# A change to a kernel

A Trainium2 kernel in Tile. Each change is traced through the code before it is run; then its result is given, and at the end why.

## The inputs

From the reference program:

~~~python
D_MODEL = 2048
BATCH = 1
SEQ = 256
DEPTH = 1
N_DIFF_HEADS = 8
DIFF_QK_DIM = 64
DIFF_V_DIM = 2 * DIFF_QK_DIM
N_DSA_HEADS = 8
DSA_HEAD_DIM = 128
N_IDX_HEADS = 16
IDX_DIM = 64
INDEX_TOPK = 256
D_FF = ((8 * D_MODEL // 3 + 255) // 256) * 256
ROPE_THETA = 500000.0
ROPE_FRACTION = 4
Q_BLOCK = 128
ADA_CHUNKS = 6
RMS_EPS = 1e-6
DIFF_Q = N_DIFF_HEADS * 2 * DIFF_QK_DIM
DIFF_K = N_DIFF_HEADS * 2 * DIFF_QK_DIM
DIFF_V = N_DIFF_HEADS * DIFF_V_DIM
DSA_Q = N_DSA_HEADS * DSA_HEAD_DIM
DSA_K = DSA_HEAD_DIM
DSA_V = DSA_HEAD_DIM
IDX_Q = N_IDX_HEADS * IDX_DIM
IDX_K = IDX_DIM
IDX_W = N_IDX_HEADS
PROJ_SIZES = (DIFF_Q, DIFF_K, DIFF_V, DSA_Q, DSA_K, DSA_V, IDX_Q, IDX_K, IDX_W)
PROJ_TOTAL = sum(PROJ_SIZES)
MIX_WIDTH = DIFF_V + N_DSA_HEADS * DSA_HEAD_DIM
kernel_name = "hybrid_diffattn_dsa_swiglu_adaln"
_drawn_inputs = setup_inputs
def setup_inputs(seed: int = 0) -> dict:
    key = jax.random.key(seed)
    ks = jax.random.split(key, 20)
    f32 = jnp.float32
    def nrm(k, shape, scale):
        return jax.random.normal(k, shape, f32) * scale
    def gain(k, shape):
        return 1.0 + 0.05 * jax.random.normal(k, shape, f32)
    x = jax.random.normal(ks[0], (BATCH, SEQ, D_MODEL), f32)
    c = jax.random.normal(ks[1], (BATCH, D_MODEL), f32)
    offset = jax.random.randint(ks[2], (BATCH, 1), 0, 1024, dtype=jnp.int32)
    positions = (jnp.arange(SEQ, dtype=jnp.int32)[None, :] + offset).astype(jnp.int32)
    return {
        "x": x,
        "c": c,
        "positions": positions,
        "w_ada": nrm(ks[3], (DEPTH, D_MODEL, ADA_CHUNKS * D_MODEL), 0.5 * D_MODEL ** -0.5),
        "b_ada": nrm(ks[4], (DEPTH, ADA_CHUNKS * D_MODEL), 0.02),
        "g_attn_pre": gain(ks[5], (DEPTH, D_MODEL)),
        "g_attn_post": gain(ks[6], (DEPTH, D_MODEL)),
        "g_ffn_pre": gain(ks[7], (DEPTH, D_MODEL)),
        "g_ffn_post": gain(ks[8], (DEPTH, D_MODEL)),
        "w_in": nrm(ks[9], (DEPTH, D_MODEL, PROJ_TOTAL), D_MODEL ** -0.5),
        "lambda_q1": nrm(ks[10], (DEPTH, DIFF_QK_DIM), 0.1),
        "lambda_k1": nrm(ks[11], (DEPTH, DIFF_QK_DIM), 0.1),
        "lambda_q2": nrm(ks[12], (DEPTH, DIFF_QK_DIM), 0.1),
        "lambda_k2": nrm(ks[13], (DEPTH, DIFF_QK_DIM), 0.1),
        "g_diff_sub": gain(ks[14], (DEPTH, DIFF_V_DIM)),
        "w_o": nrm(ks[15], (DEPTH, MIX_WIDTH, D_MODEL), MIX_WIDTH ** -0.5),
        "w_gate": nrm(ks[16], (DEPTH, D_MODEL, D_FF), D_MODEL ** -0.5),
        "w_up": nrm(ks[17], (DEPTH, D_MODEL, D_FF), D_MODEL ** -0.5),
        "w_down": nrm(ks[18], (DEPTH, D_FF, D_MODEL), D_FF ** -0.5),
    }
def setup_inputs(seed=0):
    import zlib
    import numpy as np
    out = dict(_drawn_inputs(seed))
    spreads = {}
    factors = {'g_attn_post': 3.584,
     'g_ffn_pre': 2.887,
     'g_ffn_post': 3.92,
     'lambda_q1': 8.0,
     'lambda_q2': 2.864,
     'g_diff_sub': 4.143}
    for name, (base, spread) in spreads.items():
        noise = np.random.default_rng([zlib.crc32(name.encode()), seed]).standard_normal(out[name].shape)
        drawn = base * np.exp(spread * noise) if base else spread * noise
        out[name] = __import__('jax').numpy.asarray(drawn.astype(out[name].dtype))
    for name, factor in factors.items():
        out[name] = (out[name] * factor).astype(out[name].dtype)
    return out
~~~

## The kernel

This version passes the check below.

~~~python
import math
from contextlib import ExitStack, nullcontext
import numpy as np
import concourse.bacc as _bacc
import concourse.bass as bass
import concourse.tile as tile
from concourse import mybir
from concourse.bass_utils import run_bass_kernel_spmd as _run
from concourse.masks import make_identity
from concourse._compat import with_exitstack
F32 = mybir.dt.float32
F32R = mybir.dt.float32r
I32 = mybir.dt.int32
BF16 = mybir.dt.bfloat16
AF = mybir.ActivationFunctionType
ALU = mybir.AluOpType
AX = mybir.AxisListType
PSUM = bass.MemoryType.PSUM
P = 128
S = 256
T = 2
D = 2048
KT = D // P
NPROJ = 5456
DFF = 5632
EPS = 1e-6
NEG = -(2.0 ** 100)
TOPK = min(256, S // 4)
C_DQ, C_DK, C_DV, C_SQ, C_SK, C_SV, C_IQ, C_IK, C_IW = (
    0, 1024, 2048, 3072, 4096, 4224, 4352, 5376, 5440)
LAM_INIT = 0.8 - 0.6 * math.exp(-0.3 * 0)
IDX_SCALE = (16 ** -0.5) * (64 ** -0.5)
INV_FREQ = [float(np.float32(500000.0 ** (-(2 * i) / 32.0))) for i in range(16)]
TWO_PI = 2.0 * math.pi
GROUPS = (1, 1, 2, 4, 8)
GA_DVE = (2, 3)
F_DVE = (2, 3)
A_DVE = ()
X_AT = (512, 1024, 2048)
PIN = True
RATE = (1, 1, 1, 2)
ATT = 1
FRATE = 1
RAW = 6
WB = 3
AHEAD = 3
GF_EVERY = 2
NSPLIT = 4
SIDE = 2
NCOLS = 113
CW1 = 6.28125
CW2 = 0.0019350051879882812
CW3 = TWO_PI - CW1 - CW2
class Packed:
    def __init__(self, flat):
        self.flat, self.at, self.loads = flat, 0, []
    def take(self, k0, nk, c0, n):
        a, self.at = self.at, self.at + P * nk * n
        self.loads.append((a, k0, nk, c0, n))
        return self.flat[a:self.at].rearrange("(p k n) -> p k n", k=nk, n=n)
    def lay_out(self, w):
        o = np.empty(w.size, w.dtype)
        assert self.at == w.size
        for a, k0, nk, c0, n in self.loads:
            v = w[k0 * P:(k0 + nk) * P, c0:c0 + n].reshape(nk, P, n)
            o[a:a + P * nk * n] = v.transpose(1, 0, 2).reshape(-1)
        return o
@with_exitstack
def layer(ctx, tc, x, vecs, positions, w_ada, b_ada, g_attn_post, g_ffn_post, w_in, lambda_q1,
          lambda_k1, lambda_q2, lambda_k2, w_o, w_gate, w_up, w_down, out):
    nc = tc.nc
    PE, DVE, ACT, POOL, SP = nc.tensor, nc.vector, nc.scalar, nc.gpsimd, nc.sync
    uid = [0]
    def nm(s):
        uid[0] += 1
        return f"{s}{uid[0]}"
    const = ctx.enter_context(tc.tile_pool(name="const", bufs=1))
    wp = ctx.enter_context(tc.tile_pool(name="wp", bufs=1))
    big = ctx.enter_context(tc.tile_pool(name="big", bufs=1))
    mmp = ctx.enter_context(tc.tile_pool(name="mmp", bufs=4, space=PSUM))
    trp = ctx.enter_context(tc.tile_pool(name="trp", bufs=3, space=PSUM))
    adp = ctx.enter_context(tc.tile_pool(name="adp", bufs=1, space=PSUM))
    def mm_bank():
        return mmp.tile([P, 512], F32, tag="mm", name=nm("mm"))
    def tr_bank():
        return trp.tile([P, 512], F32, tag="tr", name=nm("tr"))
    def ct(shape, name, dt=F32):
        return const.tile(shape, dt, tag=name, name=name)
    ident = ct([P, P], "ident")
    make_identity(nc, ident)
    ones = ct([P, P], "ones")
    POOL.memset(ones, 1.0)
    nhalf = ct([P, 8], "nhalf")
    POOL.memset(nhalf, -0.5)
    M = ct([P, 384], "mask")
    POOL.memset(M, 0.0)
    for c0 in (0, 256):
        POOL.affine_select(out=M[:, c0:c0 + P], in_=M[:, c0:c0 + P], pattern=[[-1, P]],
                           compare_op=ALU.is_ge, fill=NEG, base=0, channel_multiplier=1)
    warm = ct([P, 1], "warm")
    ACT.activation(warm, nhalf[:, 0:1], AF.Silu)
    sel = ct([P, 2], "sel")
    for i in range(2):
        DVE.tensor_reduce(sel[:, i:i + 1], ident[:, i::32], axis=AX.X, op=ALU.add)
    cols = ct([P, NCOLS], "cols")
    SP.dma_start(cols, vecs)
    pos_i = ct([P, T], "pos_i", I32)
    ACT.dma_start(pos_i, positions[0].rearrange("(t p) -> p t", p=P))
    class Halves:
        def __init__(self, name, nk):
            self.parts = [big.tile([P, nk, S], F32R, tag=f"big{i}", name=nm(name)) for i in range(2)]
        def __getitem__(self, at):
            return self.parts[at[1]][(at[0],) + at[2:]]
    xs = big.tile([P, T, D], F32, tag="big0", name="xs")
    xT = big.tile([P, KT, S], F32, tag="big1", name="xT")
    xd = x[0].rearrange("(t p) d -> p t d", p=P)
    for t in range(T):
        SP.dma_start(xs[:, t], xd[:, t])
    gA, bA, gF, bF = cols[:, 16:32], cols[:, 32:64], cols[:, 64:80], cols[:, 80:112]
    csil = ct([P, KT], "csil")
    ACT.activation(csil, cols[:, 0:16], AF.Silu)
    c33 = ct([P, KT, 33], "c33")
    POOL.memset(c33, 0.0)
    DVE.tensor_copy(c33[:, :, 1], csil)
    def rstd(o, ss, n, width, eng=DVE):
        t_ = const.tile([P, n], F32, tag=f"rs{n}", name=nm("rs"), bufs=2)
        eng.tensor_scalar(t_, ss, 1.0 / width, EPS, op0=ALU.mult, op1=ALU.add)
        POOL.tensor_tensor(o, t_, nhalf[:, :n], op=ALU.pow)
    def wload(rows, k0, nk, c0, n, more=None, pin=False, behind=None):
        raw = wp.tile([P, 2048], F32, tag="raw", name=nm("raw"), bufs=RAW)
        rv = raw[:, :nk * n].rearrange("p (k n) -> p k n", n=n)
        SP.dma_start(rv, rows.take(k0, nk, c0, n))
        parts = {}
        for a in range(0, nk, 2):
            m = min(2, nk - a)
            step = min(n, 1024 // m)
            for b in range(0, n, step):
                w = min(step, n - b)
                home = more[a // 2] if more else None
                if home is not None:
                    hi, lo = home
                else:
                    hi = wp.tile([P, 1024], F32R, tag="whi", name=nm("whi"), bufs=WB)
                    lo = wp.tile([P, 1024], F32R, tag="wlo", name=nm("wlo"), bufs=WB)
                hv = hi[:, :m * w].rearrange("p (k n) -> p k n", n=w)
                lv = lo[:, :m * w].rearrange("p (k n) -> p k n", n=w)
                src = rv[:, a:a + m, b:b + w]
                made = [ACT.activation(hv, src, AF.Copy)]
                with tc.issue_after(behind.ins) if behind is not None and parts else nullcontext():
                    made.append(DVE.tensor_tensor(lv, src, hv.bitcast(F32), op=ALU.subtract))
                if pin:
                    for i in made:
                        tc.keep_in_program_order(i)
                for i in range(m):
                    for q in range(0, w, 512):
                        e = min(q + 512, w)
                        parts[k0 + a + i, (b + q) // 512] = (hv[:, i, q:e], lv[:, i, q:e])
        return parts
    def mm3(ps, L, lk, t, whi, wlo, start, stop, pin=False):
        hi, lo = L[:, 0, lk, t * P:(t + 1) * P], L[:, 1, lk, t * P:(t + 1) * P]
        i = PE.matmul(ps, lhsT=hi, rhs=whi, start=start, stop=False)
        if pin:
            tc.keep_in_program_order(i)
        PE.matmul(ps, lhsT=hi, rhs=wlo, start=False, stop=False)
        PE.matmul(ps, lhsT=lo, rhs=whi, start=False, stop=stop)
    modA = ct([P, 2, KT], "modA")
    modF = ct([P, 2, KT], "modF")
    units, loaded, used, after = [], [0], [0], []
    def ada_block(col0s, n, on_pe, finish, brow=None):
        st = {}
        kk = 2048 // n
        nu = KT // kk
        nb = len(col0s)
        def new_acc(b):
            st["acc", b] = wp.tile([P, 512], F32, tag="aacc", name=nm("aacc"), bufs=2)
        def load(b, u):
            if u == 0 and brow is not None and (b == 0 or not on_pe):
                new_acc(b)
                if not on_pe:
                    POOL.memset(st["acc", b], 0.0)
                SP.dma_start(st["acc", b][0:1], brow)
            raw = wp.tile([P, 2048], F32, tag="raw", name=nm("raw"), bufs=RAW)
            st[b, u] = raw.rearrange("p (k n) -> p k n", n=n)
            SP.dma_start(st[b, u], w_ada.take(u * kk, kk, col0s[b], n))
        def use(b, u):
            if u == 0 and b == 0 and on_pe:
                st["ps"] = adp.tile([P, 512], F32, tag="ad", name=nm("ad"))
            if u == 0 and brow is None and not on_pe:
                new_acc(b)
            for i in range(kk):
                k = u * kk + i
                w = st[b, u][:, i, :]
                if on_pe:
                    j = k % 4
                    extra = brow is not None and j == 0
                    PE.matmul(st["ps"][32 * j:32 * j + 32, :n], lhsT=c33[:, k, 1 - b:33 - b], rhs=w,
                              start=(b == 0 and k < 4), stop=(b == nb - 1 and k >= 12 and not extra),
                              tile_position=(0, 32 * j))
                    continue
                acc = st["acc", b][:, :n]
                if k == 0 and brow is None:
                    DVE.tensor_scalar(acc, w, csil[:, 0:1], None, op0=ALU.mult)
                else:
                    DVE.scalar_tensor_tensor(acc, w, csil[:, k:k + 1], acc, op0=ALU.mult, op1=ALU.add)
            if u == nu - 1 and b == nb - 1:
                if on_pe:
                    if brow is None:
                        new_acc(0)
                    acc = st["acc", 0]
                    if brow is not None:
                        PE.matmul(st["ps"][0:32, :n], lhsT=ident[0:1, 0:32], rhs=acc[0:1, :n],
                                  start=False, stop=True, tile_position=(0, 0))
                    ACT.activation(acc[:, :n], st["ps"][:, :n], AF.Copy)
                    after.append(lambda: finish([acc]))
                else:
                    after.append(lambda: finish([st["acc", b] for b in range(nb)]))
        for b in range(nb):
            for u in range(nu):
                units.append((lambda b=b, u=u: load(b, u), lambda b=b, u=u: use(b, u)))
    def ada_loads():
        while loaded[0] < min(len(units), used[0] + AHEAD):
            units[loaded[0]][0]()
            loaded[0] += 1
    def ada_finish():
        while after:
            after.pop(0)()
    def ada_step(n=1):
        for _ in range(n):
            ada_finish()
            ada_loads()
            if used[0] < len(units):
                units[used[0]][1]()
                used[0] += 1
        ada_loads()
    def ada_until(n):
        if used[0] < n:
            ada_step(n - used[0])
        ada_finish()
    def ada_cols(dst, chunk, bcol, g, col, n, on_pe):
        m, k0 = n // P, col // P
        def finish(accs):
            ps = tr_bank()
            for i in range(m):
                if len(accs) == 1:
                    PE.matmul(ps[:, 2 * i:2 * i + 2], lhsT=accs[0][:, i * P:(i + 1) * P], rhs=sel,
                              start=True, stop=True)
                else:
                    for b in range(2):
                        PE.matmul(ps[:, 2 * i + b:2 * i + b + 1], lhsT=accs[b][:, i * P:(i + 1) * P],
                                  rhs=ones[:, 0:1], start=True, stop=True)
            d = dst[:, :, k0:k0 + m]
            DVE.tensor_tensor(d, ps[:, :2 * m].rearrange("p (m b) -> p b m", b=2),
                              bcol.rearrange("p (b k) -> p b k", b=2)[:, :, k0:k0 + m], op=ALU.add)
            DVE.scalar_tensor_tensor(d[:, 1], d[:, 1], 1.0, g[:, k0:k0 + m], op0=ALU.add, op1=ALU.mult)
        ada_block([chunk * D + col, (chunk + 1) * D + col], n, on_pe, finish)
    def ada_gate(G, chunk, col, on_pe):
        c0 = chunk * D + col
        def finish(accs):
            ps = tr_bank()
            PE.matmul(ps, lhsT=ones, rhs=accs[0], start=True, stop=True)
            DVE.tensor_tensor(G[:, col:col + 512], ps, G[:, col:col + 512], op=ALU.mult)
        ada_block([c0], 512, on_pe, finish, b_ada[0:1, c0:c0 + 512])
    ssx = ct([P, T], "ssx")
    rx = ct([P, T], "rx")
    for t in range(T):
        ACT.activation(xT[:, 8 * t:8 * t + 8], xs[:, t].rearrange("p (k q) -> p k q", q=S), AF.Square, accum_out=ssx[:, t:t + 1])
    rstd(rx, ssx, T, D)
    msx = ct([P, T], "msx")
    DVE.tensor_scalar(msx, ssx, 1.0 / D, EPS, op0=ALU.mult, op1=ALU.add)
    st3 = ct([P, T, 3, 5], "st3")
    POOL.memset(st3, 0.0)
    POOL.memset(st3[:, :, 0, 4:5], EPS)
    def x_tiles(k0):
        for t in range(T):
            xc = xs[:, t, k0 * P:(k0 + 4) * P]
            DVE.tensor_scalar(xc, xc, rx[:, t:t + 1], None, op0=ALU.mult)
            tr = tr_bank()
            for i in range(4):
                PE.transpose(tr[:, i * P:(i + 1) * P], xs[:, t, (k0 + i) * P:(k0 + i + 1) * P], ident)
            ACT.activation(xT[:, k0:k0 + 4, t * P:(t + 1) * P],
                           tr.rearrange("p (k q) -> p k q", k=4), AF.Copy)
    x_tiles(0)
    def make_h(H, src, mod, k, qs=slice(0, S), lk=None, on_act=True):
        lk = k if lk is None else lk
        n = qs.stop - qs.start
        hf = wp.tile([P, S], F32, tag="hf", name=nm("hf"), bufs=2)
        hi, lo = H[:, 0, lk, qs], H[:, 1, lk, qs]
        if on_act:
            ACT.activation(hf[:, :n], src, AF.Identity, bias=mod[:, 0, k:k + 1], scale=mod[:, 1, k:k + 1])
            ACT.activation(hi, hf[:, :n], AF.Copy)
        else:
            ACT.activation(hi, src, AF.Identity, bias=mod[:, 0, k:k + 1], scale=mod[:, 1, k:k + 1])
            DVE.tensor_scalar(hf[:, :n], src, mod[:, 1, k:k + 1], mod[:, 0, k:k + 1],
                              op0=ALU.mult, op1=ALU.add)
        DVE.tensor_tensor(lo, hf[:, :n], hi.bitcast(F32), op=ALU.subtract)
    ph1 = ExitStack()
    pp = ph1.enter_context(tc.tile_pool(name="pp", bufs=1))
    PR = pp.tile([P, T, NPROJ], F32, tag="PR", name="PR")
    Hs = {}
    def group_h(gi, k0, nk):
        if gi % 2:
            H = big.tile([P, 2, max(GROUPS[1::2]), S], F32R, tag="big0", name=nm("h"))
        else:
            H = pp.tile([P, 2, max(GROUPS[0::2]), S], F32R, tag="h0", name=nm("h"))
        for k in range(nk):
            make_h(H, xT[:, k0 + k, :], modA, k0 + k, lk=k)
        Hs[gi] = H
    lam_t = ct([P, 2], "lam_t")
    nlam = ct([P, 1], "nlam")
    def rope(t, c0, heads, d):
        rot = d // 4
        f = rot // 2
        n = heads * rot
        xv = PR[:, t, c0:c0 + heads * d].rearrange("p (h d) -> p h d", d=d)[:, :, :rot] \
            .rearrange("p h (s f) -> p h s f", s=2)
        cst, snt = (cs8, sn8) if f == 8 else (cs, sn)
        m1 = pp.tile([P, P], F32, tag="rp1", name=nm("rp1"), bufs=1)
        m2 = pp.tile([P, P], F32, tag="rp2", name=nm("rp2"), bufs=1)
        v1 = m1[:, :n].rearrange("p (h s f) -> p h s f", s=2, f=f)
        v2 = m2[:, :n].rearrange("p (h s f) -> p h s f", s=2, f=f)
        DVE.tensor_tensor(v1, xv, cst[:, t, None, None, :].to_broadcast([P, heads, 2, f]), op=ALU.mult)
        for s in range(2):
            DVE.tensor_tensor(v2[:, :, s, :], xv[:, :, 1 - s, :],
                               snt[:, t, s, None, :].to_broadcast([P, heads, f]), op=ALU.mult)
        DVE.tensor_tensor(xv, v1, v2, op=ALU.add)
    score = pp.tile([P, 384], F32, tag="score", name="score")
    nsel = pp.tile([P, 384], F32, tag="nsel", name="nsel")
    iwS = pp.tile([P, T, 16], F32, tag="iwS", name="iwS")
    ikT = pp.tile([P, S], F32, tag="ikT", name="ikT")
    skT = pp.tile([P, S], F32, tag="skT", name="skT")
    SEG = (slice(0, 128), slice(128, 384))
    acc_started = [False]
    def idx_keys():
        ik2 = pp.tile([P, T, 2, 64], F32, tag="on", name="ik2", bufs=2)
        tr = tr_bank()
        for t in range(T):
            src = PR[:, t, C_IK:C_IK + 64]
            DVE.tensor_copy(ik2[:, t], src[:, None, :].to_broadcast([P, 2, 64]))
            DVE.tensor_scalar(iwS[:, t], PR[:, t, C_IW:C_IW + 16], IDX_SCALE, None, op0=ALU.mult)
            PE.transpose(tr[:, t * P:(t + 1) * P], ik2[:, t].rearrange("p a b -> p (a b)"), ident)
        DVE.tensor_copy(ikT, tr[:, :S])
    def to_T(dst_cols):
        tr = tr_bank()
        for i, (t, c0) in enumerate(dst_cols):
            PE.transpose(tr[:, i * P:(i + 1) * P], PR[:, t, c0:c0 + P], ident)
        n = len(dst_cols) * P
        o = pp.tile([P, 512], F32, tag="qT", name=nm("qT"), bufs=2)
        ACT.activation(o[:, :n], tr[:, :n], AF.Copy)
        return o
    def idx_pairs(p0):
        st = {}
        def s0():
            st["q"] = to_T([(0, C_IQ + p0 * P), (1, C_IQ + p0 * P),
                            (0, C_IQ + (p0 + 1) * P), (1, C_IQ + (p0 + 1) * P)])
        def pair(j):
            sc = [tr_bank() for _ in range(2)]
            for t in range(T):
                for i in range(2):
                    r = slice(64 * i, 64 * i + 64)
                    PE.matmul(sc[i][:, SEG[t]], lhsT=st["q"][r, (2 * j + t) * P:(2 * j + t + 1) * P],
                              rhs=ikT[r, :P * (t + 1)], start=True, stop=True)
            for i in range(2):
                rl = pp.tile([P, 384], F32, tag="pT", name=nm("rl"), bufs=2)
                ACT.activation(rl, sc[i][:, :384], AF.Relu)
                h = 2 * (p0 + j) + i
                for t in range(T):
                    w = iwS[:, t, h:h + 1]
                    if not acc_started[0]:
                        DVE.tensor_scalar(score[:, SEG[t]], rl[:, SEG[t]], w, None, op0=ALU.mult)
                    else:
                        DVE.scalar_tensor_tensor(score[:, SEG[t]], rl[:, SEG[t]], w,
                                                 score[:, SEG[t]], op0=ALU.mult, op1=ALU.add)
                acc_started[0] = True
        return [s0, lambda: pair(0), lambda: pair(1)]
    jobs, newjobs, active = [], [], []
    def attn_step(admit=1):
        for _ in range(admit):
            if jobs:
                active.append(jobs.pop(0))
        for j in list(active):
            j.pop(0)()
            if not j:
                active.remove(j)
    def top_k():
        m8 = pp.tile([P, T, 8], F32, tag="m8", name="m8")
        def head():
            tr = tr_bank()
            for t in range(T):
                PE.transpose(tr[:, t * P:(t + 1) * P], PR[:, t, C_SK:C_SK + P], ident)
            DVE.tensor_copy(skT, tr[:, :S])
            DVE.tensor_tensor(score, score, M, op=ALU.add)
        def rounds(r0):
            for r in range(r0, r0 + 2):
                for t in range(T):
                    src = (score if r == 0 else nsel)[:, SEG[t]]
                    DVE.max(m8[:, t], src)
                    DVE.match_replace(nsel[:, SEG[t]], m8[:, t], src, NEG)
        def tail():
            DVE.tensor_tensor(nsel, nsel, score, op=ALU.is_equal)
            DVE.tensor_scalar(nsel, nsel, NEG, None, op0=ALU.mult)
        return [head] + [lambda r=r: rounds(r) for r in range(0, TOPK // 8, 2)] + [tail]
    mixT = [None]
    mixed = set()
    def scores(mms):
        sc = [tr_bank() for _ in range(2)]
        for t in range(T):
            for i in range(2):
                l, r = mms(i, t)
                PE.matmul(sc[i][:, SEG[t]], lhsT=l, rhs=r, start=True, stop=True)
        return sc
    def softmax_parts(sc, mask, scale):
        s = pp.tile([P, 2, 384], F32, tag="sc", name=nm("s"), bufs=2)
        mn = pp.tile([P, 2, T], F32, tag="mx", name=nm("mx"), bufs=2)
        l = pp.tile([P, 2, T], F32, tag="l", name=nm("l"), bufs=2)
        for i in range(2):
            for t in range(T):
                DVE.tensor_tensor_reduce(out=s[:, i, SEG[t]], in0=sc[i][:, SEG[t]], in1=mask[:, SEG[t]],
                                         scale=-scale, scalar=2.0 ** 120, op0=ALU.add, op1=ALU.min,
                                         accum_out=mn[:, i, t:t + 1])
            for t in range(T):
                ACT.activation(s[:, i, SEG[t]], s[:, i, SEG[t]], AF.Exp, scale=-1.0,
                               bias=mn[:, i, t:t + 1], accum_out=l[:, i, t:t + 1])
        return s, l
    def p_T(s2d):
        tr = tr_bank()
        for i in range(3):
            PE.transpose(tr[:, i * P:(i + 1) * P], s2d[:, i * P:(i + 1) * P], ident)
        o = pp.tile([P, 384], F32, tag="pT", name=nm("pT"), bufs=2)
        ACT.activation(o, tr[:, :384], AF.Copy)
        return o
    def dsa_pair(j):
        mt = mixT[0]
        c0 = C_SQ + 2 * j * P
        st = {}
        def s0():
            st["q"] = to_T([(0, c0), (1, c0), (0, c0 + P), (1, c0 + P)])
        def s1():
            qT = st["q"]
            sc = scores(lambda i, t: (qT[:, (2 * i + t) * P:(2 * i + t + 1) * P], skT[:, :P * (t + 1)]))
            st["s"], st["l"] = softmax_parts(sc, nsel, 128 ** -0.5)
        def s2():
            s, l = st["s"], st["l"]
            DVE.reciprocal(l, l)
            for i in range(2):
                for t in range(T):
                    ACT.activation(s[:, i, SEG[t]], s[:, i, SEG[t]], AF.Copy, scale=l[:, i, t:t + 1])
            st["p"] = [p_T(s[:, i]) for i in range(2)]
        def s3():
            o = tr_bank()
            v0, v1 = PR[:, 0, C_SV:C_SV + P], PR[:, 1, C_SV:C_SV + P]
            for i in range(2):
                pT, b = st["p"][i], 256 * i
                PE.matmul(o[:, b:b + P], lhsT=v0, rhs=pT[:, 0:128], start=True, stop=True)
                PE.matmul(o[:, b + P:b + 256], lhsT=v0, rhs=pT[:, 128:256], start=True, stop=False)
                PE.matmul(o[:, b + P:b + 256], lhsT=v1, rhs=pT[:, 256:384], start=False, stop=True)
            k = 8 + 2 * j
            ov = o.rearrange("p (k q) -> p k q", k=2)
            ACT.activation(mt[:, 0, k:k + 2, :], ov, AF.Copy)
            DVE.tensor_tensor(mt[:, 1, k:k + 2, :], ov, mt[:, 0, k:k + 2, :].bitcast(F32),
                              op=ALU.subtract)
            mixed.update((k, k + 1))
        return [s0, s1, s2, s3]
    def diff_head(h):
        mt = mixT[0]
        cq, ck, cv = C_DQ + h * P, C_DK + h * P, C_DV + h * P
        st = {}
        def s0():
            st["qk"] = to_T([(0, cq), (1, cq), (0, ck), (1, ck)])
        def s1():
            qk = st["qk"]
            sc = scores(lambda i, t: (qk[64 * i:64 * i + 64, t * P:(t + 1) * P],
                                      qk[64 * i:64 * i + 64, 256:256 + P * (t + 1)]))
            st["s"], st["l"] = softmax_parts(sc, M, 64 ** -0.5)
        def s2():
            s, l = st["s"], st["l"]
            rl = st["rl"] = pp.tile([P, 2, T], F32, tag="rcp", name=nm("rcp"), bufs=4)
            DVE.reciprocal(rl, l)
            w = pp.tile([P, T], F32, tag="w", name=nm("w"), bufs=2)
            DVE.scalar_tensor_tensor(w, l[:, 0, :], nlam, rl[:, 1, :], op0=ALU.mult, op1=ALU.mult)
            for t in range(T):
                DVE.scalar_tensor_tensor(s[:, 0, SEG[t]], s[:, 1, SEG[t]], w[:, t:t + 1],
                                         s[:, 0, SEG[t]], op0=ALU.mult, op1=ALU.add)
            st["a"] = p_T(s[:, 0])
        def s3():
            aT, rl = st["a"], st["rl"]
            v0, v1 = PR[:, 0, cv:cv + P], PR[:, 1, cv:cv + P]
            o = tr_bank()
            PE.matmul(o[:, 0:P], lhsT=aT[:, 0:128], rhs=v0, start=True, stop=True)
            PE.matmul(o[:, P:256], lhsT=aT[:, 128:256], rhs=v0, start=True, stop=False)
            PE.matmul(o[:, P:256], lhsT=aT[:, 256:384], rhs=v1, start=False, stop=True)
            on = st["on"] = pp.tile([P, T, P], F32, tag="on", name=nm("on"), bufs=2)
            ss = pp.tile([P, T], F32, tag="ss", name=nm("ss"), bufs=2)
            for t in range(T):
                ACT.activation(on[:, t], o[:, t * P:(t + 1) * P], AF.Square, scale=rl[:, 0, t:t + 1],
                               accum_out=ss[:, t:t + 1])
            rs = pp.tile([P, T], F32, tag="rsd", name=nm("rsd"), bufs=2)
            rstd(rs, ss, T, P)
            POOL.tensor_tensor(rs, rs, rl[:, 0, :], op=ALU.mult)
            for t in range(T):
                ACT.activation(on[:, t], o[:, t * P:(t + 1) * P], AF.Copy, scale=rs[:, t:t + 1])
        def s4():
            tr = tr_bank()
            for t in range(T):
                PE.transpose(tr[:, t * P:(t + 1) * P], st["on"][:, t], ident)
            ACT.activation(mt[:, 0, h, :], tr[:, :S], AF.Copy, scale=g08)
            DVE.scalar_tensor_tensor(mt[:, 1, h, :], tr[:, :S], g08, mt[:, 0, h, :].bitcast(F32),
                                     op0=ALU.mult, op1=ALU.subtract)
            mixed.add(h)
        return [s0, s1, s2, s3, s4]
    Ga = big.tile([P, D], F32, tag="Ga", name="Ga")
    def attend(ci):
        c0 = ci * 512
        for t in range(T):
            if ci == 10:
                rope(t, C_IQ + 12 * 64, 5, 64)
            elif ci == 9:
                rope(t, C_IQ + 4 * 64, 8, 64)
            elif ci == 8:
                rope(t, C_IQ, 4, 64)
                rope(t, C_SK, 1, 128)
            elif ci in (6, 7):
                rope(t, c0, 4, 128)
            elif ci < 4:
                rope(t, c0, 8, 64)
        if ci == 10:
            idx_keys()
            newjobs.append(idx_pairs(6))
        elif ci == 9:
            newjobs.extend([idx_pairs(2), idx_pairs(4)])
        elif ci == 8:
            newjobs.extend([idx_pairs(0), top_k()])
        elif ci in (6, 7):
            newjobs.extend([dsa_pair(2 * (ci - 6) + j) for j in range(2)])
        elif ci in (2, 3):
            newjobs.extend([diff_head(4 * (ci - 2) + j) for j in range(4)])
    g08 = ct([P, 1], "g08")
    DVE.tensor_scalar(g08, cols[:, 112:113], 1.0 - LAM_INIT, None, op0=ALU.mult)
    invf = ct([P, 16], "invf")
    for i in range(16):
        POOL.memset(invf[:, i:i + 1], INV_FREQ[i])
    posf = ct([P, T], "posf")
    DVE.tensor_copy(posf, pos_i)
    ang = ct([P, T, 16], "ang")
    for t in range(T):
        DVE.tensor_scalar(ang[:, t], invf, posf[:, t:t + 1], None, op0=ALU.mult)
    turn_i = ct([P, T, 16], "turn_i", I32)
    turn = ct([P, T, 16], "turn")
    DVE.tensor_scalar(turn, ang, 1.0 / TWO_PI, None, op0=ALU.mult)
    DVE.tensor_copy(turn_i, turn)
    DVE.tensor_copy(turn, turn_i)
    for cw in (CW1, CW2, CW3):
        DVE.scalar_tensor_tensor(ang, turn, -cw, ang, op0=ALU.mult, op1=ALU.add)
    for sgn in (1.0, -1.0):
        DVE.tensor_scalar(turn, ang, sgn * math.pi, sgn * -TWO_PI,
                          op0=ALU.is_gt if sgn > 0 else ALU.is_lt, op1=ALU.mult)
        DVE.tensor_tensor(ang, ang, turn, op=ALU.add)
    DVE.tensor_scalar(ang, ang, 3.1415925, -3.1415925, op0=ALU.min, op1=ALU.max)
    sn = ct([P, T, 2, 16], "sn")
    cs = ct([P, T, 16], "cs")
    ACT.activation(sn[:, :, 1, :], ang, AF.Sin)
    ACT.activation(cs, ang, AF.Sin, scale=0.5)
    DVE.tensor_scalar(sn[:, :, 0, :], sn[:, :, 1, :], -1.0, None, op0=ALU.mult)
    DVE.tensor_tensor(cs, cs, cs, op=ALU.mult)
    DVE.tensor_scalar(cs, cs, -2.0, 1.0, op0=ALU.mult, op1=ALU.add)
    sn8 = ct([P, T, 2, 8], "sn8")
    cs8 = ct([P, T, 8], "cs8")
    DVE.tensor_copy(sn8.rearrange("p t s f -> p (t s) f"),
                    sn.rearrange("p t s f -> p (t s) f")[:, :, ::2])
    DVE.tensor_copy(cs8, cs[:, :, ::2])
    sizes = GROUPS
    need, k0 = [], 0
    for gi, nk in enumerate(sizes):
        k = k0
        while k < k0 + nk:
            w = next(w for w in (4, 2, 1) if w <= k0 + nk - k)
            ada_cols(modA, 0, bA, gA, k * P, w * P, k not in A_DVE)
            k += w
        need.append(len(units))
        k0 += nk
    order = (0, 2, 4, 10, 9, 8, 1, 3, 5, 6, 7)
    while used[0] < need[0]:
        units[used[0]][0]()
        units[used[0]][1]()
        used[0] += 1
    loaded[0] = used[0]
    ada_finish()
    group_h(0, 0, sizes[0])
    for b in range(4):
        ada_gate(Ga, 2, b * 512, b not in GA_DVE)
    need_ga = len(units)
    for b in range(4):
        ada_cols(modF, 3, bF, gF, b * 512, 512, b not in F_DVE)
        if b == 1:
            need_f1 = len(units)
    need_f2 = len(units)
    k0 = 0
    for gi, nk in enumerate(sizes):
        first, last = gi == 0, gi == len(sizes) - 1
        if last:
            mixT[0] = Halves("mixT", KT)
            tc.keep_in_program_order(SP.dma_start(Ga, g_attn_post[0].partition_broadcast(P)))
        if gi == 2:
            lamv = wp.tile([P, 4, 64], F32, tag="hf", name="lamv", bufs=2)
            for i, lv in enumerate((lambda_q1, lambda_k1, lambda_q2, lambda_k2)):
                tc.keep_in_program_order(SP.dma_start(lamv[:, i, :], lv[0].partition_broadcast(P)))
        if gi == 3:
            for i in range(2):
                DVE.tensor_tensor(lamv[:, 2 * i], lamv[:, 2 * i], lamv[:, 2 * i + 1], op=ALU.mult)
                DVE.tensor_reduce(lam_t[:, i:i + 1], lamv[:, 2 * i], axis=AX.X, op=ALU.add)
            ACT.activation(lam_t, lam_t, AF.Exp)
            DVE.scalar_tensor_tensor(nlam, lam_t[:, 1:2], -LAM_INIT, lam_t[:, 0:1],
                                     op0=ALU.add, op1=ALU.subtract)
        W = {1: 2048, 2: 1024}.get(nk, 512)
        spans = [(c, min(W, NPROJ - c)) for c in range(0, NPROJ, W)]
        if last:
            spans = [(512 * ci, min(512, NPROJ - 512 * ci)) for ci in order]
        blocks = [(si, a) for si in range(len(spans)) for a in range(k0, k0 + nk, 4)]
        ns = len(blocks)
        banks = {}
        for bi, (si, a) in enumerate(blocks):
            s0, sw = spans[si]
            tl = wload(w_in, a, min(4, k0 + nk - a), s0, sw, pin=first and bi == 0 and PIN)
            for b in range(0, sw, 512):
                c0, n = s0 + b, min(512, sw - b)
                if a == k0:
                    banks[c0] = [mm_bank() for _ in range(T)]
                for k in range(a, min(a + 4, k0 + nk)):
                    whi, wlo = tl[k, b // 512]
                    for t in range(T):
                        mm3(banks[c0][t][:, :n], Hs[gi], k - k0, t, whi, wlo, k == k0, k == k0 + nk - 1)
                if a + 4 < k0 + nk:
                    continue
                if first and c0 in X_AT:
                    x_tiles(4 + 4 * X_AT.index(c0))
                for t in range(T):
                    dst = PR[:, t, c0:c0 + n]
                    if first:
                        ACT.activation(dst, banks[c0][t][:, :n], AF.Copy)
                    else:
                        DVE.tensor_tensor(dst, banks[c0][t][:, :n], dst, op=ALU.add)
                if last:
                    attend(c0 // 512)
            if last:
                ada_step(RATE[bi % len(RATE)])
                for _ in range(ATT):
                    attn_step()
                jobs.extend(newjobs)
                newjobs.clear()
            else:
                lo_, hi_ = need[gi], need[gi + 1]
                goal = lo_ + -(-(hi_ - lo_) * (bi + 1) // max(1, ns - 2))
                if used[0] < min(goal, hi_):
                    ada_step(min(goal, hi_) - used[0])
                elif bi == ns - 2:
                    ada_until(hi_)
                    group_h(gi + 1, k0 + nk, sizes[gi + 1])
        k0 += nk
    mt = mixT[0]
    ry = ct([P, T], "ry")
    def post(bank, t, ci, G, ss, dst, prev=None, stay=False):
        cs_ = slice(ci * 512, ci * 512 + 512)
        src = bank
        if prev is not None:
            DVE.tensor_tensor(dst[:, t, cs_], bank, dst[:, t, cs_], op=ALU.add)
            src = dst[:, t, cs_]
        j = tr_bank()
        ACT.activation(j, src, AF.Square, accum_out=ss[:, t, ci:ci + 1])
        DVE.tensor_tensor(bank if stay else dst[:, t, cs_], src, G[:, cs_], op=ALU.mult)
    def post_attn(bank, t, ci):
        cs_ = slice(ci * 512, ci * 512 + 512)
        j = tr_bank()
        ACT.activation(j, bank, AF.Square, scale=D ** -0.5, accum_out=st3[:, t, 0, ci:ci + 1])
        DVE.tensor_tensor(y[:, t, cs_], bank, Ga[:, cs_], op=ALU.mult)
        j2 = ph2.tile([P, 512], F32, tag="sil", name=nm("j2"), bufs=3)
        DVE.tensor_tensor_reduce(out=j2, in0=y[:, t, cs_], in1=x1[:, t, cs_], scale=2.0 / D, scalar=0.0,
                                 op0=ALU.mult, op1=ALU.add, accum_out=st3[:, t, 1, ci:ci + 1])
        ACT.activation(j, y[:, t, cs_], AF.Square, scale=D ** -0.5, accum_out=st3[:, t, 2, ci:ci + 1])
    def tail_pair(rows, L, kbase, nk, cs, banks, side, done):
        blocks = [(a, ci) for a in range(0, nk, 4) for ci in cs]
        for a, ci in blocks[:-3]:
            for (k, _), (whi, wlo) in wload(rows, kbase + a, 4, ci * 512, 512).items():
                for t in range(T):
                    mm3(banks[ci, t], *L(k - kbase), t, whi, wlo, k == kbase, False)
            side()
        spare = [tuple(ph2.tile([P, 1024], F32R, tag=tag, name=nm(tag)) for tag in ("xhi", "xlo"))]
        spare += [tuple(H2[:, i, k:k + 4, :].rearrange("p k q -> p (k q)") for i in range(2)) for k in (8, 12)]
        homes = (None, (None, spare[0]), spare[1:])
        tl = [(ci, wload(rows, kbase + a, 4, ci * 512, 512, homes[i])) for i, (a, ci) in enumerate(blocks[-3:])]
        for t in range(T):
            for ci, ws in tl:
                for (k, _), (whi, wlo) in ws.items():
                    mm3(banks[ci, t], *L(k - kbase), t, whi, wlo, k == kbase, k == kbase + nk - 1,
                        pin=True)
            done[0](t)
        for t in range(T):
            done[1](t)
    def side():
        if used[0] < need_f1 + SIDE:
            ada_step(1)
        for _ in range(ATT):
            attn_step()
    def need_mix(ks):
        while not mixed.issuperset(ks):
            attn_step()
    banks = {(ci, t): mm_bank() for ci in (0, 1) for t in range(T)}
    for a in (0, 4, 8, 12):
        need_mix(range(a, a + 4))
        for ci in (0, 1):
            for (k, _), (whi, wlo) in wload(w_o, a, 4, ci * 512, 512).items():
                for t in range(T):
                    mm3(banks[ci, t], mt, k, t, whi, wlo, k == 0, k == KT - 1)
            side()
    while jobs or active:
        attn_step()
    ph1.close()
    ph2 = ctx.enter_context(tc.tile_pool(name="ph2", bufs=1))
    x1 = ph2.tile([P, T, D], F32, tag="x1", name="x1")
    for t in range(T):
        tc.keep_in_program_order(SP.dma_start(x1[:, t], xd[:, t]))
    y = ph2.tile([P, T, D], F32, tag="y", name="y")
    ada_until(need_ga)
    for ci in (0, 1):
        for t in range(T):
            post_attn(banks[ci, t], t, ci)
    H2 = ph2.tile([P, 2, KT, S], F32R, tag="h2", name="h2")
    sst = ct([P, T], "sst")
    mean = ct([P, T, 3], "mean")
    r1 = ct([P, T], "r1")
    dg = [ph2.tile([P, P], F32, tag=f"dg{t}", name=f"dg{t}") for t in range(T)]
    def h2_tiles(t, k0, k1):
        qs = slice(t * P, (t + 1) * P)
        for k in range(k0, k1, 4):
            tr = tr_bank()
            for i in range(4):
                PE.matmul(tr[:, i * P:(i + 1) * P], lhsT=x1[:, t, (k + i) * P:(k + i + 1) * P],
                          rhs=dg[t], start=True, stop=True)
            for i in range(0, 4, 2):
                hf = wp.tile([P, S], F32, tag="hf", name=nm("hf"), bufs=2)
                for j in range(2):
                    src, kk = tr[:, (i + j) * P:(i + j + 1) * P], k + i + j
                    sc, sh = modF[:, 1, kk:kk + 1], modF[:, 0, kk:kk + 1]
                    if j:
                        ACT.activation(hf[:, P:], src, AF.Identity, bias=sh, scale=sc)
                    else:
                        DVE.tensor_scalar(hf[:, :P], src, sc, sh, op0=ALU.mult, op1=ALU.add)
                hi, lo = (H2[:, h, k + i:k + i + 2, qs] for h in range(2))
                hv = hf.rearrange("p (k q) -> p k q", k=2)
                ACT.activation(hi, hv, AF.Copy)
                made = DVE.tensor_tensor(lo, hv, hi.bitcast(F32), op=ALU.subtract)
                if t == k == i == 0:
                    first_h[0] = made
    def residual(t):
        for ci in (2, 3):
            post_attn(banks[ci, t], t, ci)
        DVE.tensor_reduce(mean[:, t], st3[:, t], axis=AX.X, op=ALU.add)
        rt = ry[:, t:t + 1]
        POOL.tensor_tensor(rt, mean[:, t, 0:1], nhalf[:, 0:1], op=ALU.pow)
        m = mean[:, t, 1:2]
        keep = tc.keep_in_program_order
        keep(DVE.scalar_tensor_tensor(m, mean[:, t, 2:3], rt, m, op0=ALU.mult, op1=ALU.add))
        keep(DVE.scalar_tensor_tensor(m, m, rt, msx[:, t:t + 1], op0=ALU.mult, op1=ALU.add))
        POOL.tensor_tensor(r1[:, t:t + 1], m, nhalf[:, 0:1], op=ALU.pow)
        keep(with_x(t, 0, 512))
        keep(DVE.tensor_scalar(dg[t], ident, r1[:, t:t + 1], None, op0=ALU.mult))
        keep(with_x(t, 512, 512))
    first_h = [None]
    def with_x(t, c, n):
        cs_ = slice(c, c + n)
        return DVE.scalar_tensor_tensor(x1[:, t, cs_], y[:, t, cs_], ry[:, t:t + 1], x1[:, t, cs_],
                                        op0=ALU.mult, op1=ALU.add)
    def first_half(t):
        if t == 0:
            ada_until(need_f1)
        h2_tiles(t, 0, 8)
        tc.keep_in_program_order(with_x(t, 1024, 1024))
    banks = {(ci, t): mm_bank() for ci in (2, 3) for t in range(T)}
    tail_pair(w_o, lambda k: (mt, k), 0, KT, (2, 3), banks, side, (residual, first_half))
    ssf = ct([P, T, 4], "ssf")
    NG = (4, 4, 3)
    fc = 0
    for gi, ng in enumerate(NG):
        gT = Halves("gT", 16)
        def gslot(k):
            return gT, k
        parts = {}
        if gi == 0:
            part = ph2.tile([P, 8, 512], F32, tag="y", name="part")
            part2 = big.tile([P, 4, 512], F32, tag="Ga", name="part2")
            part3 = [ph2.tile([P, T, 512], F32, tag=tag, name="part3" + tag) for tag in ("xhi", "xlo")]
            def part_of(lc, wi, t):
                if lc < 2:
                    return part[:, 4 * lc + 2 * wi + t, :]
                if lc == 2:
                    return part2[:, 2 * wi + t, :]
                return part3[wi][:, t, :]
            for lc in range(NSPLIT):
                for wi, w in enumerate((w_gate, w_up)):
                    banks = [mm_bank() for _ in range(T)]
                    for a in range(0, 8, 4):
                        tl = wload(w, a, 4, lc * 512, 512, behind=None if lc or wi else first_h[0])
                        for t in range(T):
                            for (k, _), (whi, wlo) in tl.items():
                                mm3(banks[t], H2, k, t, whi, wlo, k == 0, k == 7)
                        if used[0] < need_f2:
                            ada_step(min(FRATE, need_f2 - used[0]))
                    for t in range(T):
                        pt = parts[lc, wi, t] = part_of(lc, wi, t)
                        ACT.activation(pt, banks[t], AF.Copy)
            ada_until(need_f2)
            for t in range(T):
                h2_tiles(t, 8, 16)
        for lc in range(ng):
            if fc == NSPLIT - 1:
                Gf = big.tile([P, D], F32, tag="Ga", name="Gf")
                tc.keep_in_program_order(SP.dma_start(Gf, g_ffn_post[0].partition_broadcast(P)))
                for b in range(4):
                    ada_gate(Gf, 5, b * 512, False)
            c0 = fc * 512
            sil = []
            for wi, w in enumerate((w_gate, w_up)):
                banks = [mm_bank() for _ in range(T)]
                first = 8 if (lc, wi, 0) in parts else 0
                for a in range(first, KT, 4):
                    for (k, _), (whi, wlo) in wload(w, a, 4, c0, 512).items():
                        for t in range(T):
                            mm3(banks[t], H2, k, t, whi, wlo, k == first, k == KT - 1)
                    if fc >= NSPLIT - 1 and (a // 4) % GF_EVERY == 0:
                        ada_step()
                for t in range(T):
                    src = banks[t]
                    if first:
                        src = parts[lc, wi, t]
                        DVE.tensor_tensor(src, banks[t], src, op=ALU.add)
                    if wi == 0:
                        s_ = ph2.tile([P, 512], F32, tag="sil", name=nm("sil"), bufs=3)
                        ACT.activation(s_, src, AF.Silu)
                        sil.append(s_)
                    else:
                        DVE.tensor_tensor(sil[t], src, sil[t], op=ALU.mult)
                        tr = tr_bank()
                        for i in range(4):
                            PE.transpose(tr[:, i * P:(i + 1) * P], sil[t][:, i * P:(i + 1) * P], ident)
                        g, k = gslot(4 * lc)
                        qs = slice(t * P, (t + 1) * P)
                        tv = tr.rearrange("p (k q) -> p k q", k=4)
                        ACT.activation(g[:, 0, k:k + 4, qs], tv, AF.Copy)
                        DVE.tensor_tensor(g[:, 1, k:k + 4, qs], tv,
                                          g[:, 0, k:k + 4, qs].bitcast(F32), op=ALU.subtract)
            fc += 1
        if gi == 0:
            ff = ph2.tile([P, T, D], F32, tag="y", name="ff")
        def partial(bank, t, ci):
            dst = ff[:, t, ci * 512:ci * 512 + 512]
            if gi == 0:
                ACT.activation(dst, bank, AF.Copy)
            else:
                DVE.tensor_tensor(dst, bank, dst, op=ALU.add)
        kbase = (fc - ng) * 4
        nk = ng * 4
        last = gi == len(NG) - 1
        for ci in range(2 if last else 4):
            banks = [mm_bank() for _ in range(T)]
            for a in range(0, nk, 4):
                for (k, _), (whi, wlo) in wload(w_down, kbase + a, 4, ci * 512, 512).items():
                    g, gk = gslot(k - kbase)
                    for t in range(T):
                        mm3(banks[t], g, gk, t, whi, wlo, k == kbase, k == kbase + nk - 1)
            for t in range(T):
                if not last:
                    partial(banks[t], t, ci)
                else:
                    post(banks[t], t, ci, Gf, ssf, ff, prev=True)
    od = out[0].rearrange("(t p) d -> p t d", p=P)
    def out_block(t, ci):
        cs_ = slice(ci * 512, ci * 512 + 512)
        DVE.scalar_tensor_tensor(ff[:, t, cs_], banks[ci, t] if ci > 1 else ff[:, t, cs_], ry[:, t:t + 1],
                                 x1[:, t, cs_], op0=ALU.mult, op1=ALU.add)
        SP.dma_start(od[:, t, cs_], ff[:, t, cs_])
    def finish_out(t):
        for ci in (2, 3):
            post(banks[ci, t], t, ci, Gf, ssf, ff, prev=True, stay=True)
            if t:
                out_block(0, ci)
        DVE.tensor_reduce(sst[:, t:t + 1], ssf[:, t], axis=AX.X, op=ALU.add)
        rstd(ry[:, t:t + 1], sst[:, t:t + 1], 1, D)
        for ci in range(4 if t else 2):
            out_block(t, ci)
    banks = {(ci, t): mm_bank() for ci in (2, 3) for t in range(T)}
    tail_pair(w_down, gslot, kbase, nk, (2, 3), banks, lambda: None, (finish_out, lambda t: None))
NAMES = ("x", "vecs", "positions", "w_ada", "b_ada", "g_attn_post", "g_ffn_post", "w_in",
         "lambda_q1", "lambda_k1", "lambda_q2", "lambda_k2", "w_o", "w_gate", "w_up", "w_down")
PACKED = ("w_ada", "w_in", "w_o", "w_gate", "w_up", "w_down")
def kernel(**inputs):
    b = inputs["b_ada"][0]
    rows = [inputs["c"][0], inputs["g_attn_pre"][0], b[:4096], inputs["g_ffn_pre"][0], b[6144:10240],
            inputs["g_diff_sub"][0]]
    inputs["vecs"] = np.concatenate([np.asarray(r) for r in rows]).reshape(NCOLS, P).T
    arrays = {n: np.ascontiguousarray(inputs[n]) for n in NAMES}
    nc = _bacc.Bacc("TRN2", target_bir_lowering=False, num_devices=1)
    args = {}
    for n, a in arrays.items():
        shape = (a.size,) if n in PACKED else a.shape
        ap = nc.dram_tensor(f"in_{n}_dram", shape, mybir.dt.from_np(a.dtype), kind="ExternalInput").ap()
        args[n] = Packed(ap) if n in PACKED else ap
    o = nc.dram_tensor("out_0_dram", (1, S, D), F32, kind="ExternalOutput").ap()
    with tile.TileContext(nc, schedule_with_timeline_sim=True) as tc:
        layer(tc, *args.values(), o)
    for n in PACKED:
        arrays[n] = args[n].lay_out(arrays[n][0])
    r = _run(nc, [{f"in_{n}_dram": a for n, a in arrays.items()}], core_ids=[0])
    return r.results[0]["out_0_dram"]
~~~

## The check

Each version is built for the chip and then run in the instruction-level simulator with its race detector on. The run must end, and the outputs must be finite and agree with the reference within bounds. A version can fail by a data race, a semaphore race, a deadlock, NaN or inf, wrong values, a read of memory that it has not written, or a refusal by the build. The simulator fills memory that was never written with NaN and refuses most reads of bytes that still belong to an earlier tile. Tile gives a tile its slot at its first write; tiles of one tag take their slots in the order in which the code first writes them, while other ready work may be reordered; a deadlock over slots is found when the kernel is built.

## Change 1, to the kernel above

~~~diff
--- before.py
+++ after.py
@@ -33,8 +33,6 @@
 INV_FREQ = [float(np.float32(500000.0 ** (-(2 * i) / 32.0))) for i in range(16)]
 TWO_PI = 2.0 * math.pi
 GROUPS = (1, 1, 2, 4, 8)
-GA_DVE = (2, 3)
-F_DVE = (2, 3)
 A_DVE = ()
 X_AT = (512, 1024, 2048)
 PIN = True
@@ -172,7 +170,7 @@
         nu = KT // kk
         nb = len(col0s)
         def new_acc(b):
-            st["acc", b] = wp.tile([P, 512], F32, tag="aacc", name=nm("aacc"), bufs=2)
+            st["acc", b] = wp.tile([P, max(n, 512)], F32, tag=f"aacc{max(n, 512)}", name=nm("aacc"))
         def load(b, u):
             if u == 0 and brow is not None and (b == 0 or not on_pe):
                 new_acc(b)
@@ -253,13 +251,27 @@
                               bcol.rearrange("p (b k) -> p b k", b=2)[:, :, k0:k0 + m], op=ALU.add)
             DVE.scalar_tensor_tensor(d[:, 1], d[:, 1], 1.0, g[:, k0:k0 + m], op0=ALU.add, op1=ALU.mult)
         ada_block([chunk * D + col, (chunk + 1) * D + col], n, on_pe, finish)
-    def ada_gate(G, chunk, col, on_pe):
+    def ada_gate(G, chunk, col, n, on_pe):
         c0 = chunk * D + col
         def finish(accs):
+            for c in range(0, n, 512):
+                ps = tr_bank()
+                PE.matmul(ps, lhsT=ones, rhs=accs[0][:, c:c + 512], start=True, stop=True)
+                gs = slice(col + c, col + c + 512)
+                DVE.tensor_tensor(G[:, gs], ps, G[:, gs], op=ALU.mult)
+        ada_block([c0], n, on_pe, finish, b_ada[0:1, c0:c0 + n])
+    def ada_half(dst, which, chunk, bcol, g, col):
+        k0 = col // P
+        def finish(accs):
             ps = tr_bank()
-            PE.matmul(ps, lhsT=ones, rhs=accs[0], start=True, stop=True)
-            DVE.tensor_tensor(G[:, col:col + 512], ps, G[:, col:col + 512], op=ALU.mult)
-        ada_block([c0], 512, on_pe, finish, b_ada[0:1, c0:c0 + 512])
+            for i in range(8):
+                PE.matmul(ps[:, i:i + 1], lhsT=accs[0][:, i * P:(i + 1) * P], rhs=ones[:, 0:1],
+                          start=True, stop=True)
+            d = dst[:, which, k0:k0 + 8]
+            DVE.tensor_tensor(d, ps[:, :8], bcol[:, which * KT + k0:which * KT + k0 + 8], op=ALU.add)
+            if which:
+                DVE.scalar_tensor_tensor(d, d, 1.0, g[:, k0:k0 + 8], op0=ALU.add, op1=ALU.mult)
+        ada_block([(chunk + which) * D + col], 1024, False, finish)
     ssx = ct([P, T], "ssx")
     rx = ct([P, T], "rx")
     for t in range(T):
@@ -585,13 +597,15 @@
     loaded[0] = used[0]
     ada_finish()
     group_h(0, 0, sizes[0])
-    for b in range(4):
-        ada_gate(Ga, 2, b * 512, b not in GA_DVE)
+    for b in range(2):
+        ada_gate(Ga, 2, b * 512, 512, True)
+    ada_gate(Ga, 2, 1024, 1024, False)
     need_ga = len(units)
-    for b in range(4):
-        ada_cols(modF, 3, bF, gF, b * 512, 512, b not in F_DVE)
-        if b == 1:
-            need_f1 = len(units)
+    for b in range(2):
+        ada_cols(modF, 3, bF, gF, b * 512, 512, True)
+    need_f1 = len(units)
+    for which in range(2):
+        ada_half(modF, which, 3, bF, gF, 1024)
     need_f2 = len(units)
     k0 = 0
     for gi, nk in enumerate(sizes):
@@ -813,8 +827,8 @@
             if fc == NSPLIT - 1:
                 Gf = big.tile([P, D], F32, tag="Ga", name="Gf")
                 tc.keep_in_program_order(SP.dma_start(Gf, g_ffn_post[0].partition_broadcast(P)))
-                for b in range(4):
-                    ada_gate(Gf, 5, b * 512, False)
+                for b in range(2):
+                    ada_gate(Gf, 5, b * 1024, 1024, False)
             c0 = fc * 512
             sil = []
             for wi, w in enumerate((w_gate, w_up)):
~~~

### Trace

**Step 1. The diff, in order.**
- Constants `GA_DVE` and `F_DVE` are removed.
- `new_acc`: the tag `aacc` with `bufs=2` becomes `aacc512` or `aacc1024`, shape `[P, max(n, 512)]`, with no `bufs` argument. The pool `wp` has `bufs=1`.
- `ada_gate` gains `n`. Its finish loops over 512-column pieces, one `tr` bank each.
- `ada_half` is new: one 1024-column half on DVE, eight one-column matmuls into one `tr` bank.
- Unit list: gates for Ga are two of 512 on PE and one of 1024 on DVE. modF gets two PE `ada_cols`, then two `ada_half`.
- Gf: two gates of 1024 on DVE.

**Step 2. Removed names.** The only uses of `GA_DVE` and `F_DVE` were the two loops that the diff rewrites. `A_DVE = ()` stays and is still read. No dangling name.

**Step 3. Shapes with n = 1024.** `kk = 2048 // 1024 = 2`, `nu = 8`. A raw tile of 2048 floats viewed as `(k n)` gives 2 × 1024. The DVE branch uses `acc = st["acc", b][:, :n]`, 1024 wide, in SBUF. The gate's brow is `b_ada[0:1, c0:c0 + n]`, 1024 elements into `acc[0:1]`, after `POOL.memset(..., 0.0)`. Each matmul in the finish is 512 fp32 wide, one bank. These are legal.

**Step 4. `ada_half` indices.** `bF = cols[:, 80:112]` holds shift in 0:16 and scale in 16:32; `which * KT + k0` with k0 = 8 gives 8:16 and 24:32. `modF[:, which, 8:16]` is written. For which = 1 the extra operation gives (1 + scale) · g. The columns `(3 + which) * D + 1024` match the former second halves. The eight matmuls each write a separate column with `start=True, stop=True`, so a cleared bit harms no partial sum. The values are right.

**Step 5. Packed weights.** w_ada is 2048 × 12288. The takes cover chunks 0 and 1 (cols modA), 2 (512 + 512 + 1024), 3 and 4 (two 512 blocks each, then a 1024 half each) and 5 (two 1024s). Every column is taken once, so `self.at == w.size` holds.

**Step 6. Space.** `wp` goes from 4096 B for `aacc` to 2048 + 4096 = 6144 B. In the first phase: wp = 49152 (raw) + 24576 (whi, wlo) + 6144 + 2048 (hf) = 81920. big = 16384 · 2 + 8192 = 40960. pp = 43648 + 16384 + 1024 + 3072 + 128 + 2048 + 2048 + 4096 + 3072 + 6144 + 240 = 81904. const is about 6792. The sum is 211576 B, against about 208 KiB, the usable size the Trainium skill gives in "SBUF — State Buffer". Rounding small tiles up to 32 B adds about 744 B, giving 212320. It fits narrowly. Any scratch inside `make_identity` is not printed. In the second phase ph2 holds 16384 · 2 + 32768 + 1024 + 6144 + 8192 = 80896, which is less than pp.

**Step 7. Unit numbers.** modA groups of 1, 1, 2, 4, 8 tiles give 2, 2, 4, 8, 16 units, so `need = [2, 4, 8, 16, 32]`. Unit 31 is the last use of the last modA block (n = 512, b = 1, u = 3). Gate 0 is units 32–35, gate 1 is 36–39, the DVE gate 40–47, modF cols 48–63, the halves 64–79.

**Step 8. Is one `aacc512` slot enough between the last modA block and gate 0?** `ada_step` runs `ada_finish()`, then `ada_loads()`, then the use. `ada_loads` goes on while `loaded[0] < min(len(units), used[0] + AHEAD)`, with AHEAD = 3.
- used = 29: loads up to unit 31.
- used = 30: loads unit 32. That is gate 0's `load(0, 0)`, with brow set and b == 0, so `new_acc(0)` makes tile G of tag `aacc512`, and `SP.dma_start(st["acc", b][0:1], brow)` is its first write. Unit 30 is used after this.
- used = 31: loads unit 33, then uses unit 31. It is the final use with `brow is None`, so `new_acc(0)` makes tile C, also of tag `aacc512`. Its first write is `ACT.activation(acc[:, :n], st["ps"][:, :n], AF.Copy)`.

In code order G is first written before C. Tiles of one tag take slots in that order, so G has the sole slot and C waits for G's release.

**Step 9. What releases G?** G's last reader is gate 0's finish, `PE.matmul(ps, lhsT=ones, rhs=accs[0][:, c:c + 512], ...)`. Before it comes `ACT.activation(acc[:, :n], st["ps"][:, :n], AF.Copy)`, which writes G from gate 0's accumulation. That PSUM tile comes from `adp.tile([P, 512], F32, tag="ad", ...)` in a pool with `bufs=1`, first written by the matmul of unit 32. The last modA block's own `ad` tile holds the slot until it is read by the ACT copy into C.

The cycle is:
- copy into C waits for G's slot;
- G waits for gate 0's finish;
- gate 0's finish waits for gate 0's matmuls;
- those wait for the `ad` slot;
- that slot waits for the copy into C.

**Step 10. Can reordering break it?** Other ready work may move, but C cannot be first written ahead of G, and the unit 32 matmul has no second `ad` slot. Under the old `bufs=2` G and C could be live together. No other buffer opens the cycle, and it also blocks `group_h(4, ...)`, which needs modA from C's finish.

**Step 11. The other neighbours on these tags.** Gate 1's acc is loaded at used = 34, before gate 0's finish in code, but nothing in gate 0 needs it: it merely waits. The modF cols make their acc at the final use, after gate 1's finish. `aacc1024`: the DVE gate's acc is released by its finish at the next step; half 0 and half 1 allocate in `use`, after the previous `ada_finish`. Gf's second acc waits for the first gate's finish, which needs nothing from it. No further cycle shows.

**Step 12. Weighing.** The arithmetic, shapes and packing look sound, and the space fits by a small margin. The fault in steps 8 and 9 does not depend on timing: single-slot `aacc512` and single-slot `ad` are taken in opposite orders by the last modA block and the first gate. The build should find this slot deadlock, before any simulation.

Verdict before the run: it deadlocks (chance of passing: 4 in 100).

### Result

The version deadlocked.

~~~text
DeadlockException: Deadlock detected!
Tile aacc260_1444 (needed by I-1445, InstActivation from kernel.py::211) is waiting for a slot of tag 'aacc512' of pool 'wp' (bufs=1); all of that tag's slots are held by aacc250_1392.
Tile ad295_1603 (needed by I-1604, InstMatmult from kernel.py::194) is waiting for a slot of tag 'ad' of pool 'adp' (bufs=1); all of that tag's slots are held by ad223_1243.
Tile raw316_1708 (needed by I-1709, InstDMACopy from kernel.py::130) is waiting for a slot of tag 'raw' of pool 'wp' (bufs=6); all of that tag's slots are held by raw251_1394, raw252_1400, raw261_1446, raw296_1608, raw307_1664, raw315_1706.
If the tiles on a line above must be live at the same time, raise bufs= for their tag or give some of them another tag.
  line 920, in kernel: with tile.TileContext(nc, schedule_with_timeline_sim=True) as tc:
~~~

## Trying a fix

Steps 8 and 9 found this fault: `aacc250_1392` is gate 0's tile, `aacc260_1444` the last modA block's copy, `ad223_1243` the bank it must empty, `ad295_1603` gate 0's bank. Claiming PE-gate accumulators in `use`, after the earlier finish, orders the slots without the bytes of a second buffer.

~~~diff
--- before.py
+++ after.py
@@ -173,8 +173,7 @@
             st["acc", b] = wp.tile([P, max(n, 512)], F32, tag=f"aacc{max(n, 512)}", name=nm("aacc"))
         def load(b, u):
-            if u == 0 and brow is not None and (b == 0 or not on_pe):
+            if u == 0 and brow is not None and not on_pe:
                 new_acc(b)
-                if not on_pe:
-                    POOL.memset(st["acc", b], 0.0)
+                POOL.memset(st["acc", b], 0.0)
                 SP.dma_start(st["acc", b][0:1], brow)
             raw = wp.tile([P, 2048], F32, tag="raw", name=nm("raw"), bufs=RAW)
@@ -184,4 +183,7 @@
             if u == 0 and b == 0 and on_pe:
                 st["ps"] = adp.tile([P, 512], F32, tag="ad", name=nm("ad"))
+                if brow is not None:
+                    new_acc(0)
+                    SP.dma_start(st["acc", 0][0:1], brow)
             if u == 0 and brow is None and not on_pe:
                 new_acc(b)
~~~

At unit 32 the finish of the last modA block is already traced, so its accumulator takes and frees `aacc512` before gate 0's. Gate 1 at unit 36 likewise follows gate 0's finish. No bytes are added, so the trace's narrow total stands. The second Gf gate still claims `aacc1024` ahead of the first one's finish, but nothing that finish needs depends on it. The remaining risks are a hidden slot cycle and the unprinted scratch. Chance of passing: 87 in 100.

The patched version passed the check.

The run confirms that the claim in `use` removes the cycle, and that no second slot cycle or space fault lay behind it; the patched version was not run on a chip. The patch cures the fault and keeps the whole change. It gives up the bias row's early load for the PE gates, whose DMA now stands beside the gate's first matmul. A non-empty `A_DVE` that holds the first k of a block of two or four tiles would need mending too: both accumulators of such a block must be live together, with the single `aacc512` slot.

## Why change 1 failed

The deciding rule, stated with the check, is that tiles of one tag are first written, and so take their slots, in code order. A look-ahead that traces a later block's first write before an earlier block's therefore hands it the slot first. Before the change, `bufs=2` on `aacc` let both accumulators live together, so the order of their first writes did no harm.

On a chip. The build stops while the instructions are being ordered, so no program exists and nothing reaches a chip.

The trace in hindsight. The forecast was right. Steps 8 and 9 decided it, and they hold.

The unit numbers (`need = [2, 4, 8, 16, 32]`, gate 0 at 32–35) and the sums 81920, 40960, 81904, 211576 and 744 recount the same.

The trace did not foresee the `raw` line, which likely follows from the same cycle: later loads hold the six slots while their users are stuck. The failing run left open the `aacc1024` tiles of step 11. The patched version has the same pool sizes and the same 1024-wide gates and halves, and it passed, so both the narrow space of step 6 and these tiles hold there.

To carry over. When a tag shared by prefetched and late-allocated tiles loses a slot, list their first writes in code order with the look-ahead, and check whether the early tile's release waits, through data or through the slots of any tag, for something that needs the late tile.
